# A change to a kernel

A Trainium2 kernel in raw Bass. Each change is traced through the code before it is run; then its result is given, and at the end why.

## The inputs

From the reference program:

~~~python
D_MODEL = 1024
BATCH = 1
SEQ = 512
DEPTH = 1
GRID_W = 64
HEAD_DIM_A = 128
N_Q_HEADS_A = 8
N_KV_HEADS_A = 2
ROPE_THETA = 10000.0
Q_BLOCK = 128
HEAD_DIM_B = 64
N_HEADS_PER_DIL = 4
DIL_PAIRS = ((128, 1), (512, 4), (2048, 16))
N_HEADS_B = N_HEADS_PER_DIL * len(DIL_PAIRS)
BAND_BLOCK = 64
N_REL_BUCKETS = 32
REL_MAX_DIST = 1024
D_FF = 4 * D_MODEL
D_PLE = 256
NORM_EPS = 1e-6
NEG_INF = -1e30
SPLIT_SIZES = (
    N_Q_HEADS_A * HEAD_DIM_A,
    N_KV_HEADS_A * HEAD_DIM_A,
    N_KV_HEADS_A * HEAD_DIM_A,
    N_HEADS_B * HEAD_DIM_B,
    N_HEADS_B * HEAD_DIM_B,
    N_HEADS_B * HEAD_DIM_B,
    D_MODEL,
    D_MODEL,
)
D_IN_PROJ = sum(SPLIT_SIZES)
MEM_LEN = 256
RET_HEADS = 4
RET_HEAD_DIM = 128
RET_WIDTH = RET_HEADS * RET_HEAD_DIM
DIFF_HEADS = 4
DIFF_HALF_DIM = 64
DIFF_V_DIM = 2 * DIFF_HALF_DIM
DIFF_WIDTH = DIFF_HEADS * DIFF_V_DIM
MIX_WIDTH = RET_WIDTH + DIFF_WIDTH
IN_COLS = 4 * RET_WIDTH + 3 * DIFF_WIDTH
MEM_HEADS = 4
D_FF_2 = 2816
EPS = 1e-6
def setup_inputs(seed=0):
    out = dict(first_inputs(seed))
    for name, value in second_inputs(seed + 1).items():
        if name != "x":
            out[name + "_2"] = value
    return out
def setup_inputs(seed=0):
    import zlib
    import numpy as np
    out = dict(_drawn_inputs(seed))
    spreads = {}
    factors = {'norm_mix_g': 6.079,
     'b_gate': 8.0,
     'q_norm_g': 8.0,
     'k_norm_g': 8.0,
     'norm_ple_g': 7.14,
     'norm_ffn1_2': 5.686,
     'ret_norm_2': 8.0,
     'diff_q_norm_2': 8.0,
     'diff_k_norm_2': 8.0,
     'diff_norm_2': 8.0,
     'norm_mem_q_2': 8.0,
     'norm_mem_kv_2': 8.0,
     'mem_q_norm_2': 8.0,
     'mem_k_norm_2': 8.0,
     'norm_ffn2_2': 8.0,
     'norm_out_2': 2.88}
    for name, (base, spread) in spreads.items():
        noise = np.random.default_rng([zlib.crc32(name.encode()), seed]).standard_normal(out[name].shape)
        drawn = base * np.exp(spread * noise) if base else spread * noise
        out[name] = __import__('jax').numpy.asarray(drawn.astype(out[name].dtype))
    for name, factor in factors.items():
        out[name] = (out[name] * factor).astype(out[name].dtype)
    return out
~~~

## The kernel

This version passes the check below. Parts that the changes do not touch are left out, as marked.

~~~python
import math
from contextlib import ExitStack
import concourse.bass as bass
import concourse.mybir as mybir
import numpy as np
P = 128
SEQ = 512
D = 1024
KT = D // P
F32 = mybir.dt.float32
F32R = mybir.dt.float32r
ALU = mybir.AluOpType
ACT = mybir.ActivationFunctionType
AX = mybir.AxisListType
EPS = 1e-6
NEG = -1e30
LOWEST = -3e38
HD_A = 128
HEADS_A = 8
HD_B = 64
HEADS_B = 4
LAM_INIT = 0.8 - 0.6 * math.exp(-0.3 * 0)
MEM = 256
QT = SEQ // P
STAGES = [
    ("b_proj", 18, 18), ("a_proj", 12, 12), ("gates", 16, 16), ("out_b", 2, 8), ("out_a", 8, 8), ("out", 8, 8),
    ("ff1a", 16, 16), ("ff2a", 16, 8), ("ff1b", 16, 16), ("ff2b", 16, 8), ("ple", 2, 8), ("ple_gate", 8, 8),
    ("f1in_a", 32, 32), ("f1out_a", 16, 8), ("f1in_b", 12, 12), ("f1out_b", 8, 8),
    ("ret_proj", 12, 12), ("diff_proj", 16, 16), ("mem_kv", 16, 16), ("mix_out", 8, 8),
    ("mem_q", 8, 8), ("mem_o", 8, 8),
    ("f2in_a", 32, 32), ("f2out_a", 16, 8), ("f2in_b", 12, 12), ("f2out_b", 8, 8),
]
U0, G0 = {}, {}
_u = _g = 0
for _name, _units, _outs in STAGES:
    U0[_name], G0[_name] = _u, _g
    _u += _units
    _g += _outs
UNITS = _u
RAW = 6
assert UNITS % RAW == 0
STATS = (["x0", "k0", "k1"] + [f"q{h}" for h in range(HEADS_A)] + ["mlp", "ple", "f1", "fin", "mix", "mem"])
for _h in range(4):
    if _h:
        STATS += [f"dq{_h - 1}", f"dk{_h - 1}"]
    STATS += [f"gn{_h}"]
STATS += ["dq3", "dk3"] + [f"do{h}" for h in range(4)] + [f"mk{h}" for h in range(4)]
STATS += ["memq"] + [f"mq{h}" for h in range(4)] + ["f2", "out"]
STAT = {s: i for i, s in enumerate(STATS)}
RESIDUALS = {tag: i for i, tag in enumerate(["x0", "out", "ff2b", "ple_gate", "f1out_b", "mix_out", "mem_o", "f2out_b"])}
HIDDEN0 = {"ff1a": 1, "ff1b": 17, "f1in_a": 33, "f1in_b": 49, "f2in_a": 55, "f2in_b": 71}
MUL0 = {"f1in_a": 1, "f1in_b": 17, "f2in_a": 23, "f2in_b": 39}
WIDE0 = {"dilated": 0, "full": 16, "diff": 48, "mem": 80}
TILES0 = {"dilated": 0, "full": 16, "diff": 48, "mem": 64}
GAINS = {}
_c = 0
for _name, _n in [("norm_mix_g", 8), ("norm_mlp_g", 8), ("norm_ple_g", 8), ("norm_ffn1_2", 8), ("norm_mix_2", 8),
                  ("norm_mem_q_2", 8), ("norm_mem_kv_2", 8), ("norm_ffn2_2", 8), ("norm_out_2", 8),
                  ("b_gate", 16), ("q_g", 1), ("q_rot", 1), ("k_g", 1), ("k_rot", 1), ("ret", 1), ("dq", 1), ("dk", 1),
                  ("do", 1), ("mq", 2), ("mk", 2), ("lam", 4), ("final", 8)]:
# ... lines 61 to 66 stand in the diff
SKEW1 = ROW1 - 1
W_BIAS0 = SEQ + 3
def counted(value):
    return max(value, 0) if isinstance(value, int) else value
def build(nc, wstream, xT, pT, memT, gains, mats, rope, hot, relb, decay, alibi, out):
    with ExitStack() as ctx:
        def sem(name):
# ... lines 74 to 100 stand in the diff
        h2_lo = sb(ctx, "h2_lo", [P, KT, SEQ], F32R)
        with ExitStack() as first:
            ar = sb(first, "arena1", [P, 32 * SEQ + 3084 + 1024])
        with ExitStack() as first:
            hid_hi = sb(first, "hid_hi", [P, 16, SEQ], F32R)
            hid_lo = sb(first, "hid_lo", [P, 16, SEQ], F32R)
            pw = sb(first, "pw", [P, KT, SEQ])
        with ExitStack() as first:
# ... lines 109 to 115 stand in the diff
        def blk(t, i):
            return t[:, i * SEQ:(i + 1) * SEQ]
        def z_a(i):
            return blk(ar, i)
        va_tok = ar[:, 12 * SEQ:14 * SEQ].rearrange("p (t c) -> p t c", t=QT)
        def z_b(i):
            return blk(ar, 14 + i)
        vb_tok = ar[:, 26 * SEQ:32 * SEQ].rearrange("p (g t c) -> p g t c", g=3, t=4)
        bias0 = ar[:, 32 * SEQ:32 * SEQ + 4 * W_BIAS0].rearrange("p (h c) -> p h c", h=4)
        bias12 = ar[:, 32 * SEQ + 4 * W_BIAS0:32 * SEQ + 4 * W_BIAS0 + 1024].rearrange("p (h c) -> p h c", h=4)
        ob_T = ar[:, 32 * SEQ + 3084:32 * SEQ + 3084 + 1024].rearrange("p (b t) -> p b t", b=2)
        hot_s = ar[0:33, 0:N_HOT]
        def gate_z(i):
            return blk(ar, 14 + i)
        pa = [blk(ar, 30), blk(ar, 31)]
        pt_a = ar[:, 32 * SEQ:36 * SEQ].rearrange("p (t c) -> p t c", t=QT)
        cos_t, sin_t = blk(btmp, 14), blk(btmp, 15)
        def v_raw(i):
            return blk(btmp, i)
        pS = [btmp[:, 6 * SEQ + 768 * j:6 * SEQ + 768 * (j + 1)] for j in range(2)]
        pT_b = [btmp[:, 9 * SEQ + 768 * j:9 * SEQ + 768 * (j + 1)] for j in range(2)]
        osb = [btmp[:, 12 * SEQ + 256 * j:12 * SEQ + 256 * (j + 1)] for j in range(2)]
        brow = btmp[0:4, 13 * SEQ:13 * SEQ + N_HOT]
        def a2(i):
            return ar2[:, i, :]
        rq0, rk0, rv0, dq0, dk0, dv0, dt0 = 0, 4, 8, 12, 16, 20, 24
        SD_OFF = [0, 512, 896, 1152]
        sd = ar2[:, 28:31, :].rearrange("p a b -> p (a b)")
        alibi_s = btmp[:, 12 * SEQ:16 * SEQ].rearrange("p (h c) -> p h c", h=4)
        mem_raw = ar2[:, 12:16, :].rearrange("p a b -> p (a b)").rearrange("p (k t) -> p k t", k=KT)
        pt_2 = ar2[:, 0:4, :]
        rstd_mem = ar2[:, 30, MEM:2 * MEM]
        mem_k = ar2[:, 4:8, :].rearrange("p a b -> p (a b)").rearrange("p (k t) -> p k t", k=KT)
        mem_v = ar2[:, 8:12, :].rearrange("p a b -> p (a b)").rearrange("p (k t) -> p k t", k=KT)
        mv_tok = ar2[:, 20:24, :].rearrange("p a b -> p (a b)").rearrange("p (k t) -> p k t", k=2)
        acc_t = ctx.enter_context(nc.psum_tensor("acc", [P, 2, SEQ], F32))
        sc_t = ctx.enter_context(nc.psum_tensor("sc", [P, 2, SEQ], F32))
        tp_t = ctx.enter_context(nc.psum_tensor("tp", [P, 2, SEQ], F32))
        ob = ctx.enter_context(nc.psum_tensor("ob", [P, SEQ], F32))
        st = ctx.enter_context(nc.psum_tensor("st", [P, SEQ], F32))
        acc = [acc_t[:, b, :] for b in range(2)]
        sc = [sc_t[:, b, :] for b in range(2)]
        tp = [tp_t[:, b, :] for b in range(2)]
        sc_w = sc_t[:].rearrange("p a b -> p (a b)")
        tp_w = tp_t[:].rearrange("p a b -> p (a b)")
        row_d = nc.dram_tensor("bias_rows", [4, N_HOT], F32).ap()
        skew0_d = nc.dram_tensor("bias_skew0", [4, P, ROW0], F32)
        skew1_d = nc.dram_tensor("bias_skew1", [4, 2, P, ROW1], F32)
        w_landed = [sem(f"w_landed{i}") for i in range(RAW)]
        w_rounded = sem("w_rounded")
        w_split = sem("w_split")
        w_used = sem("w_used")
        acc_read = sem("acc_read")
        x_in = [sem(f"x_in{i}") for i in range(4)]
        gain_in, mat_in, hot_in, relb_in = sem("gain_in"), sem("mat_in"), sem("hot_in"), sem("relb_in")
        stat_sum, stat_v, stat_ln, stat_exp = sem("stat_sum"), sem("stat_v"), sem("stat_ln"), sem("stat_exp")
        stat_step, stat_rstd = sem("stat_step"), sem("stat_rstd")
        hr_used = sem("hr_used")
        S = {}
        def s(name):
            if name not in S:
                S[name] = sem(name)
            return S[name]
        scores, row_max, probs = sem("scores"), sem("row_max"), sem("probs")
        row_inv, turned, turned_copy = sem("row_inv"), sem("turned"), sem("turned_copy")
        h_hi, h_lo, h_sq, h_sum = sem("h_hi"), sem("h_lo"), sem("h_sq"), sem("h_sum")
        hid_hi_done, hid_lo_done = sem("hid_hi_done"), sem("hid_lo_done")
        pair_silu, pair_mul = sem("pair_silu"), sem("pair_mul")
        def blocks0(tag):
            return KT * RESIDUALS[tag]
        def sums0(tag):
            return (KT + 1) * RESIDUALS[tag]
        STATQ_HR = [q for q in STATS if q not in ("x0", "mlp", "ple", "f1", "mix", "mem", "memq", "f2", "out")]
        HRI = {q: i for i, q in enumerate(STATQ_HR)}
        def unit(pe, u, slot, dst, xh, xl, n_k=KT, start=True, stop=True, ready=None, k0=0, k1=KT, used=1):
            for half in range(2):
                ks = [k for k in range(4 * half, 4 * half + 4) if k < n_k and k0 <= k < k1]
                if not ks:
                    continue
                pe.wait_ge(w_split, 2 * u + half + 1)
                for k in ks:
                    if ready is not None and ready[1] + k > 0:
                        pe.wait_ge(ready[0], ready[1] + k)
                    first, last = start and k == 0, stop and k == n_k - 1
                    nc.tensor.matmul(dst, w_hi[:, slot, k, :], xh[:, k, :], start=first, stop=False)
# ... lines 201 to 230 left out
        def stat_pe(pe, name, parts, waits, lhs=None, width=SEQ):
# ... lines 232 to 235 left out
            for j, part in enumerate(parts):
                m = nc.tensor.matmul(st[:, 0:width], ones if lhs is None else lhs, part,
# ... lines 238 to 270 left out
        def split_act(act, tag, n, b, hi, gname, src_wait):
            act.wait_ge(*src_wait)
            act.nop(nofuse=True)
            if hi is not None:
                nc.scalar.activation(hi[:, n, :], x[:, n, :], ACT.Identity, scale=gain[:, GAINS[gname] + n:GAINS[gname] + n + 1] if isinstance(n, int) else gain[:, bass.ds(n + GAINS[gname], 1)]).then_inc(h_hi, 1)
# ... lines 276 to 278 left out
        def split_dve(dve, tag, n, b, hi, lo, gname):
            if hi is not None:
                dve.wait_ge(h_hi, n + (blocks0(tag) + 1))
                nc.vector.scalar_tensor_tensor(lo[:, n, :], x[:, n, :], gain[:, GAINS[gname] + n:GAINS[gname] + n + 1] if isinstance(n, int) else gain[:, bass.ds(n + GAINS[gname], 1)],
# ... lines 283 to 328 left out
        def b_o_turn_pe(pe, r):
# ... lines 330 to 332 left out
            for c in range(2):
                m = nc.tensor.transpose(st[:, c * P:(c + 1) * P], osb[r % 2][:, c * P:(c + 1) * P], ident)
# ... lines 335 to 351 left out
        def mixer_b_pe(pe):
# ... lines 353 to 366 left out
            for c in range(6):
                pe.wait_ge(s("b_v"), counted(c - 1))
                for t in range(4):
                    m = nc.tensor.transpose(tp[c % 2][:, t * P:(t + 1) * P], v_of(c, t), ident)
# ... lines 371 to 373 left out
            for st_ in range(16):
# ... lines 375 to 391 left out
                for kt in range(6):
                    m = nc.tensor.transpose(tp_w[:, kt * P:(kt + 1) * P], pS[st_ % 2][:, kt * P:(kt + 1) * P], ident)
# ... lines 394 to 396 left out
        def mixer_b_act(act):
# ... lines 398 to 401 left out
            def exp(st_):
                act.wait_ge(row_max, st_ + 1)
                nc.scalar.activation(pS[st_ % 2], pS[st_ % 2], ACT.Exp, bias=nmax[:, st_ % 4:st_ % 4 + 1],
                                     accum_out=lsum[:, st_ % 4:st_ % 4 + 1]).then_inc(probs, 1)
# ... lines 406 to 421 left out
        def mixer_b_dve(dve):
            def scored(st_):
# ... lines 424 to 428 left out
                nc.vector.tensor_tensor_reduce(pS[st_ % 2][:, 0:512], sc_w[:, 0:512], bias0[:, i, 3 - r:3 - r + SEQ], 1.0,
                                               LOWEST, ALU.add, ALU.max, mx[:, 0:1]).then_inc(s("b_tt0"), 1)
                nc.vector.tensor_tensor_reduce(pS[st_ % 2][:, 512:768], sc_w[:, 512:768], bias12[:, i, :], 1.0,
                                               LOWEST, ALU.add, ALU.max, mx[:, 1:2]).then_inc(s("b_tt"), 1)
                dve.wait_ge(s("b_tt"), st_ + 1)
                nc.vector.tensor_scalar(nmax[:, st_ % 4:st_ % 4 + 1], mx[:, 0:1], mx[:, 1:2], -1.0,
                                        ALU.max, ALU.mult).then_inc(row_max, 1)
            def b_norm(st_):
                r, i = divmod(st_, 4)
                dve.wait_ge(probs, st_ + 1)
                nc.vector.reciprocal(rl[:, st_ % 4:st_ % 4 + 1], lsum[:, st_ % 4:st_ % 4 + 1]).then_inc(row_inv, 1)
# ... lines 440 to 442 left out
                nc.vector.tensor_scalar(osb[r % 2][:, i * 64:(i + 1) * 64], ob[:, i * 64:(i + 1) * 64],
                                        rl[:, st_ % 4:st_ % 4 + 1], None, ALU.mult).then_inc(s("b_on"), 1)
# ... lines 445 to 466 left out
        def rope_turn_pe(pe, j):
            pe.wait_ge(stat_v, STAT[item_stat(j)] + 1)
            nc.tensor.matmul(st[:], rotm, z_a(item(j)), start=True, stop=True).then_inc(s("a_rot"), 1)
# ... lines 470 to 489 left out
        def mixer_a_pe(pe):
            def v_turn(c):
                pe.wait_ge(acc_read, G0["a_proj"] + 12)
                pe.wait_ge(turned_copy, 16)
                for t in range(4):
                    m = nc.tensor.transpose(tp[c][:, t * P:(t + 1) * P], z_a(2 + c)[:, t * P:(t + 1) * P], ident)
# ... lines 496 to 501 left out
            def turn(h, qt):
# ... lines 503 to 506 left out
                for kt in range(QT):
                    t = nc.tensor.transpose(tp[m % 2][:, kt * P:(kt + 1) * P], pa[m % 2][:, kt * P:(kt + 1) * P], ident)
# ... lines 509 to 543 left out
        def mixer_a_act(act):
            def exp(h, qt):
# ... lines 546 to 549 left out
                nc.scalar.activation(pa[m % 2], sc[m % 2], ACT.Exp, bias=nmax[:, m % 4:m % 4 + 1],
                                     accum_out=lsum[:, m % 4:m % 4 + 1]).then_inc(probs, 1)
# ... lines 552 to 583 left out
        def mixer_a_dve(dve):
            def top(h, qt):
                m = 4 * h + qt
                dve.wait_ge(scores, WIDE0["full"] + m + 1)
                nc.vector.tensor_reduce(nmax[:, m % 4:m % 4 + 1], sc[m % 2], AX.X, ALU.max, negate=True).then_inc(row_max, 1)
            def norm(h, qt):
                m = 4 * h + qt
                dve.wait_ge(probs, WIDE0["full"] + m + 1)
                nc.vector.reciprocal(rl[:, m % 4:m % 4 + 1], lsum[:, m % 4:m % 4 + 1]).then_inc(row_inv, 1)
                dve.wait_ge(row_inv, TILES0["full"] + m + 1)
                nc.vector.tensor_scalar(pa[m % 2], pa[m % 2], rl[:, m % 4:m % 4 + 1], None, ALU.mult).then_inc(s("a_norm"), 1)
# ... lines 595 to 620 left out
        def merge_pe(pe):
            pe.wait_ge(s("m_oblo"), 2)
            for n in range(8):
                u, half, first = U0["out_b"] + n // 4, (n // 2) % 2, 4 * ((n // 2) % 2) + 2 * (n % 2)
# ... lines 625 to 627 left out
                for k in range(2):
                    nc.tensor.matmul(acc[n % 2], w_hi[:, u % 2, first + k, :], h1_hi[:, k, :], start=k == 0, stop=False)
                    nc.tensor.matmul(acc[n % 2], w_hi[:, u % 2, first + k, :], h1_lo[:, k, :], start=False, stop=False)
                    m = nc.tensor.matmul(acc[n % 2], w_lo[:, u % 2, first + k, :], h1_hi[:, k, :], start=False, stop=k == 1)
# ... lines 632 to 683 left out
        def ple_pe(pe):
            pe.wait_ge(s("p_lo"), 2)
            for n in range(8):
                u, half, first = U0["ple"] + n // 4, (n // 2) % 2, 4 * ((n // 2) % 2) + 2 * (n % 2)
# ... lines 688 to 690 left out
                for k in range(2):
                    nc.tensor.matmul(acc[n % 2], w_hi[:, u % 2, first + k, :], h2_hi[:, k, :], start=k == 0, stop=False)
                    nc.tensor.matmul(acc[n % 2], w_hi[:, u % 2, first + k, :], h2_lo[:, k, :], start=False, stop=False)
                    m = nc.tensor.matmul(acc[n % 2], w_lo[:, u % 2, first + k, :], h2_hi[:, k, :], start=False, stop=k == 1)
# ... lines 695 to 706 left out
        def ple_act(act):
            stat_act(act, "ple", rstd[:])
            for n in range(8):
# ... lines 710 to 712 left out
                nc.scalar.activation(h2_hi[:, n, :], x[:, n, :], ACT.Identity, scale=gain2[:, n:n + 1]).then_inc(h_hi, 1)
# ... lines 714 to 717 left out
        def ple_dve(dve):
# ... lines 719 to 727 left out
            for n in range(8):
# ... lines 729 to 737 left out
                nc.vector.scalar_tensor_tensor(h2_lo[:, n, :], x[:, n, :], gain2[:, n:n + 1], h2_hi[:, n, :].bitcast(F32),
# ... lines 739 to 778 left out
        def swiglu_pe(pe, f, src_tag, stat, xh, xl):
            if f == "f1":
# ... lines 781 to 783 left out
                nc.tensor.matmul(sc[0], ones, ssum[:], start=True, stop=True).then_inc(stat_sum, 1)
# ... lines 785 to 820 left out
        def d_stat_pe(pe, j):
            stat_pe(pe, d_stat_name(j), [sq[:, j % 2, :]], [(s("d_sq"), j + 1)], lhs=ones64)
        def d_v_turn_pe(pe, h):
            pe.wait_ge(s("d_vraw"), h + 1)
            for t in range(4):
                m = nc.tensor.transpose(tp[1][:, t * P:(t + 1) * P], a2(32)[:, t * P:(t + 1) * P], ident)
# ... lines 827 to 837 left out
        def d_scored_dve(dve, h, qt, m):
# ... lines 839 to 845 left out
            nc.vector.tensor_tensor_reduce(p_d[m][(e // 2) % 2][:, 0:w], sc[m][:, 0:w], alibi_s[:, h, SEQ - w:SEQ], 1.0,
                                           LOWEST, ALU.add, ALU.max, mx[:, e % 8:e % 8 + 1]).then_inc(s("d_tt"), 1)
            dve.wait_ge(s("d_tt"), e + 1)
            nc.vector.tensor_scalar(nmax[:, e % 8:e % 8 + 1], mx[:, e % 8:e % 8 + 1], -1.0, None, ALU.mult).then_inc(row_max, 1)
        def retention_pe(pe):
            pe.wait_ge(acc_read, G0["ret_proj"] + 4)
            for h in range(4):
                pe.wait_ge(s("r_v"), counted(h - 1))
                for t in range(4):
                    m = nc.tensor.transpose(tp[h % 2][:, t * P:(t + 1) * P], a2(dv0 + h)[:, t * P:(t + 1) * P], ident)
# ... lines 856 to 862 left out
            for h in range(4):
# ... lines 864 to 888 left out
                nc.tensor.matmul(tp[0], ones, tmp[:, 0, :], start=True, stop=True).then_inc(s("r_mu"), 1)
# ... lines 890 to 998 left out
        def diff_pe(pe):
# ... lines 1000 to 1005 left out
            def turn(h, qt):
# ... lines 1007 to 1010 left out
                for kt in range(qt + 1):
                    m = nc.tensor.transpose(tp[e % 2][:, kt * P:(kt + 1) * P], p_d[0][e % 2][:, kt * P:(kt + 1) * P], ident)
# ... lines 1013 to 1042 left out
        def diff_act(act):
            def exp(h, qt, m):
# ... lines 1045 to 1048 left out
                nc.scalar.activation(p, p, ACT.Exp, bias=nmax[:, e % 8:e % 8 + 1], accum_out=lsum[:, e % 8:e % 8 + 1]).then_inc(probs, 1)
# ... lines 1050 to 1084 left out
        def diff_dve(dve):
            dve.wait_ge(s("lam_ready"), 1)
            def combine(h, qt):
# ... lines 1088 to 1091 left out
                nc.vector.reciprocal(rl[:, k:k + 2], lsum[:, k:k + 2]).then_inc(row_inv, 1)
                p0, p1 = p_d[0][(e // 2) % 2][:, 0:w], p_d[1][(e // 2) % 2][:, 0:w]
                dve.wait_ge(row_inv, TILES0["diff"] + e // 2 + 1)
                nc.vector.tensor_scalar(p0, p0, rl[:, k:k + 1], None, ALU.mult).then_inc(s("d_p0"), 1)
                nc.vector.tensor_scalar(rl[:, k + 1:k + 2], rl[:, k + 1:k + 2], lam_t[:, 3:4], None, ALU.mult).then_inc(s("d_c1"), 1)
                dve.wait_ge(s("d_p0"), e // 2 + 1)
                dve.wait_ge(s("d_c1"), e // 2 + 1)
                nc.vector.scalar_tensor_tensor(p0, p1, rl[:, k + 1:k + 2], p0, ALU.mult, ALU.add).then_inc(s("d_a"), 1)
# ... lines 1100 to 1134 left out
        def mv_turn_pe(pe, pair):
# ... lines 1136 to 1138 left out
            for c in range(2):
                for t in range(2):
                    m = nc.tensor.transpose(tp[pair % 2][:, t * 256 + c * P:t * 256 + (c + 1) * P],
                                            mem_v[:, 2 * pair + c, t * P:(t + 1) * P], ident)
# ... lines 1143 to 1185 left out
        def mem_pe(pe):
# ... lines 1187 to 1202 left out
            def turn(h, qt):
# ... lines 1204 to 1207 left out
                for kt in range(2):
                    t = nc.tensor.transpose(tp[m % 2][:, kt * P:(kt + 1) * P], a2(28 + m % 2)[:, kt * P:(kt + 1) * P], ident)
# ... lines 1210 to 1254 left out
        def mem_act(act):
# ... lines 1256 to 1261 left out
            def exp(h, qt):
# ... lines 1263 to 1265 left out
                nc.scalar.activation(a2(28 + m % 2)[:, 0:MEM], sc[m % 2][:, 0:MEM], ACT.Exp, bias=nmax[:, m % 4:m % 4 + 1],
                                     accum_out=lsum[:, m % 4:m % 4 + 1]).then_inc(probs, 1)
# ... lines 1268 to 1270 left out
                act.wait_ge(s("n_pv"), 2 * h)
                nc.scalar.copy(pt_2[:, 0:2, qt * P:(qt + 1) * P], tp[m % 2][:, 0:MEM].rearrange("p (t c) -> p t c", t=2)).then_inc(turned_copy, 1)
            def high(h, c):
                act.wait_ge(s("n_pv"), 2 * h + c + 1)
                nc.scalar.copy(h2_hi[:, 2 * h + c, :], (ob, st)[c][:]).then_inc(s("n_hi"), 1)
            q_sq(0)
            q_sq(1)
            stat_act(act, "mq0", hr[:])
            exp(0, 0)
            exp(0, 1)
            for h in range(4):
                if h < 3:
                    q_sq(2 * h + 2)
                    q_sq(2 * h + 3)
                exp(h, 2)
                copy_pt(h, 0)
                exp(h, 3)
                copy_pt(h, 1)
                if h < 3:
                    stat_act(act, f"mq{h + 1}", hr[:])
                copy_pt(h, 2)
                copy_pt(h, 3)
                if h < 3:
                    exp(h + 1, 0)
                    exp(h + 1, 1)
                high(h, 0)
                high(h, 1)
            residual_act(act, "mem_o", h1_hi, "norm_ffn2_2")
        def mem_dve(dve):
            stat_dve(dve, "memq", rstd[:], D)
            def q_norm(h):
                stat_dve(dve, f"mq{h}", hr[:], 256)
                for c in range(2):
                    z = a2(12 + 2 * h + c)
                    nc.vector.scalar_tensor_tensor(z, z, g_col("mq", c), hr[:], ALU.mult, ALU.mult).then_inc(s("mq_done"), 1)
                dve.wait_ge(s("mq_done"), 2 * h + 2)
                dve.sem_inc(hr_used, 1)
            def top(h, qt):
                m = 4 * h + qt
                dve.wait_ge(scores, WIDE0["mem"] + m + 1)
                nc.vector.tensor_reduce(nmax[:, m % 4:m % 4 + 1], sc[m % 2][:, 0:MEM], AX.X, ALU.max, negate=True).then_inc(row_max, 1)
            def norm(h, qt):
                m = 4 * h + qt
                dve.wait_ge(probs, WIDE0["mem"] + m + 1)
                nc.vector.reciprocal(rl[:, m % 4:m % 4 + 1], lsum[:, m % 4:m % 4 + 1]).then_inc(row_inv, 1)
                dve.wait_ge(row_inv, TILES0["mem"] + m + 1)
                p = a2(28 + m % 2)[:, 0:MEM]
                nc.vector.tensor_scalar(p, p, rl[:, m % 4:m % 4 + 1], None, ALU.mult).then_inc(s("n_norm"), 1)
            def low(h, c):
                dve.wait_ge(s("n_hi"), 2 * h + c + 1)
                nc.vector.tensor_tensor(h2_lo[:, 2 * h + c, :], (ob, st)[c][:], h2_hi[:, 2 * h + c, :].bitcast(F32), ALU.subtract).then_inc(s("n_lo"), 1)
            scaled1(dve, "mem_q", 0, a2(12))
            scaled1(dve, "mem_q", 1, a2(13))
            q_norm(0)
            scaled1(dve, "mem_q", 2, a2(14))
            top(0, 0)
            top(0, 1)
            for h in range(4):
                norm(h, 0)
                norm(h, 1)
                if 2 * h + 3 < 8:
                    scaled1(dve, "mem_q", 2 * h + 3, a2(12 + 2 * h + 3))
                top(h, 2)
                top(h, 3)
                norm(h, 2)
                norm(h, 3)
                if h < 3:
                    q_norm(h + 1)
                if 2 * h + 4 < 8:
                    scaled1(dve, "mem_q", 2 * h + 4, a2(12 + 2 * h + 4))
                if h < 3:
                    top(h + 1, 0)
                    top(h + 1, 1)
                low(h, 0)
                low(h, 1)
            residual_dve(dve, "mem_o", 1.0, 1, h1_hi, h1_lo, "norm_ffn2_2")
        block = ctx.enter_context(nc.Block())
        @block.sync
        def _(sp):
            sp.dma_start(gain[:], gains).then_inc(gain_in, 16)
# ... lines 1351 to 1357 stand in the diff
            sp.dma_start(relb_s[0:32, :], relb).then_inc(relb_in, 16)
            for j in range(4, RAW):
                sp.dma_start(w_raw[:, j], wstream[j]).then_inc(w_landed[j], 16)
            with sp.Fori(1, UNITS // RAW) as i:
                for j in range(RAW):
                    sp.wait_ge(w_split, 2 * RAW * i + 2 * (j - RAW) + 2)
                    sp.dma_start(w_raw[:, j], wstream[RAW * i + j]).then_inc(w_landed[j], 16)
            for n in range(KT):
                sp.wait_ge(s("y_done"), n + 1)
                sp.dma_start(out[:, n, :], x[:, n, :]).then_inc(s("stored"), 16)
            sp.wait_ge(s("stored"), 16 * KT)
        def split_unit(pool, i, j):
            raw, slot = j, j % 2
            for half in range(2):
                ks = slice(4 * half, 4 * half + 4)
                if half == 0:
                    pool.wait_ge(w_landed[raw], 16 * i + 16)
                    pool.nop(nofuse=True)
                pool.wait_ge(w_used, counted(2 * RAW * i + 2 * j + half - 3))
                pool.nop(nofuse=True)
                nc.gpsimd.tensor_scalar(w_hi[:, slot, ks, :], w_raw[:, raw, ks, :], 1.0, 0.0, ALU.mult, ALU.add).then_inc(w_rounded, 1)
                pool.wait_ge(w_rounded, 2 * RAW * i + 2 * j + half + 1)
                nc.gpsimd.tensor_tensor(w_lo[:, slot, ks, :], w_raw[:, raw, ks, :], w_hi[:, slot, ks, :].bitcast(F32),
                                        ALU.subtract).then_inc(w_split, 1)
        @block.gpsimd
        def _(pool):
            for j in range(RAW):
                split_unit(pool, 0, j)
            with pool.Fori(1, UNITS // RAW) as i:
                for j in range(RAW):
                    split_unit(pool, i, j)
        @block.tensor
        def _(pe):
            out1(pe, "b_proj", 0, 0, h1_hi, h1_lo, ready=(h_lo, blocks0("x0") + 1))
            pe.wait_ge(s("relb_one"), 1)
            pe.wait_ge(relb_in, 16)
# ... lines 1394 to 1400 stand in the diff
                m = nc.tensor.matmul(sc[g][0:4, 0:ROW1], relb_s[:, 4 + 4 * g:8 + 4 * g],
                                     hot_s[:, ROW0 + g * ROW1:ROW0 + (g + 1) * ROW1], start=True, stop=True)
            m.then_inc(s("row_made"), 1)
            out1(pe, "b_proj", 1, 1, h1_hi, h1_lo)
            out_loop(pe, "b_proj", 2, 18, h1_hi, h1_lo)
            pe.wait_ge(s("row_copied"), 4)
            pe.wait_ge(s("lam_prod"), 1)
            nc.tensor.matmul(sc[1][:, 0:2], ones, lam_t[:, 0:2], start=True, stop=True).then_inc(s("lam_sum"), 1)
            pe.wait_ge(s("lam_exp"), 1)
            mixer_b_pe(pe)
            mixer_a_pe(pe)
            merge_pe(pe)
            out1(pe, "out", 0, 0, h1_hi, h1_lo, ready=(s("m_lo"), 1))
            out1(pe, "out", 1, 1, h1_hi, h1_lo)
            out_loop(pe, "out", 2, 8, h1_hi, h1_lo)
            normed_pe(pe, "ff1a", "mlp", "out", h2_hi, h2_lo, 16)
            out2(pe, "ff2a", hid_hi, hid_lo, HIDDEN0["ff1a"])
            out_loop(pe, "ff1b", 0, 16, h2_hi, h2_lo)
            out2(pe, "ff2b", hid_hi, hid_lo, HIDDEN0["ff1b"])
            ple_pe(pe)
            swiglu_pe(pe, "f1", "ple_gate", "f1", h2_hi, h2_lo)
            normed_pe(pe, "ret_proj", "mix", "f1out_b", h1_hi, h1_lo, 12)
            retention_pe(pe)
            pe.wait_ge(s("mem_lo"), 8)
            diff_pe(pe)
            mix_out_pe(pe)
            mem_pe(pe)
            swiglu_pe(pe, "f2", "mem_o", "f2", h1_hi, h1_lo)
            stat_pe(pe, "out", [ssum[:]], [(h_sum, sums0("f2out_b") + KT + 1)])
        @block.scalar
        def _(act):
            ln_exp_tables()
            for count in (hid_hi_done, pair_silu, s("relu_sq")):
                act.sem_inc(count, 1)
            act.wait_ge(gain_in, 16)
            for n in range(KT):
                act.wait_ge(x_in[n // 2], 16)
                nc.scalar.activation(h1_hi[:, n, :], x[:, n, :], ACT.Identity, scale=g_col("norm_mix_g", n)).then_inc(h_hi, 1)
            for n in range(KT):
                split_act(act, "x0", n, n % 2, None, None, (x_in[n // 2], 16))
            act.wait_ge(s("row_made"), 1)
            nc.scalar.copy(brow[:, 0:SEQ], sc[0][0:4, :]).then_inc(s("row_copied"), 1)
            act.wait_ge(s("row_made"), 2)
            nc.scalar.copy(brow[:, SEQ:2 * SEQ], sc[1][0:4, :]).then_inc(s("row_copied"), 1)
            stat_act(act, "x0", rstd[:])
            act.wait_ge(s("row_made"), 3)
            for g in range(2):
                nc.scalar.copy(brow[:, ROW0 + g * ROW1:ROW0 + (g + 1) * ROW1], sc[g][0:4, 0:ROW1]).then_inc(s("row_copied"), 1)
            act.wait_ge(s("row_copied"), 4)
            act.dma_start(row_d, brow).then_inc(s("row_out"), 16)
            act.wait_ge(s("row_out"), 16)
            act.dma_start(btmp[:, 14 * SEQ:16 * SEQ], rope).then_inc(s("rope_in"), 16)
            for h in range(4):
                act.dma_start(skew0_d[h], bass.AP(row_d.tensor, h * N_HOT, [[0, P], [1, ROW0]])).then_inc(s("rows_rep"), 16)
                act.dma_start(skew1_d[h].rearrange("g p n -> p g n"),
                              bass.AP(row_d.tensor, h * N_HOT + ROW0, [[0, P], [ROW1, 2], [1, ROW1]])).then_inc(s("rows_rep"), 16)
            act.wait_ge(s("rows_rep"), 16 * 8)
            for h in range(4):
                act.dma_start(bias0[:, h, :], bass.AP(skew0_d, h * P * ROW0 + 508, [[SKEW0, P], [1, W_BIAS0]])).then_inc(s("bias_in"), 16)
                for g in range(2):
                    act.dma_start(bias12[:, h, g * P:(g + 1) * P],
                                  bass.AP(skew1_d, (2 * h + g) * P * ROW1 + P - 1, [[SKEW1, P], [1, P]])).then_inc(s("bias_in"), 16)
            act.wait_ge(s("lam_sum"), 1)
            nc.scalar.activation(lam_t[:, 0:2], sc[1][:, 0:2], ACT.Exp).then_inc(s("lam_exp"), 1)
            mixer_b_act(act)
            mixer_a_act(act)
            merge_act(act)
            residual_act(act, "out", h2_hi, "norm_mlp_g")
            stat_act(act, "mlp", rstd[:])
            relu2_act(act, "ff1a", 16)
            relu2_act(act, "ff1b", 16)
            p_split_act(act)
            residual_act(act, "ff2b", h1_hi, "norm_ple_g")
            ple_act(act)
            swiglu_act(act, "f1", "f1", h1_hi, "norm_mix_2")
            stat_act(act, "mix", rstd[:])
            mem_in_act(act)
            retention_act(act)
            diff_act(act)
            mix_out_act(act)
# ... lines 1481 to 1484 left out
        def _(dve):
            nc.vector.memset(relb_s[32:33, :], 1.0).then_inc(s("relb_one"), 1)
# ... lines 1487 to 1493 left out
            nc.vector.tensor_tensor(gain2[:], gain[:, f:f + KT], gain[:, f1:f1 + KT], ALU.mult).then_inc(s("gain2_done"), 1)
            for name, cols, scale in (("q_g", 2, HD_A ** -0.5), ("dq", 1, 64 ** -0.5), ("mq", 2, 256 ** -0.5),
                                      ("do", 1, 1.0 - LAM_INIT)):
                col = GAINS[name]
                nc.vector.tensor_scalar(gain[:, col:col + cols], gain[:, col:col + cols], scale, None,
                                        ALU.mult).then_inc(s("gain_scaled"), 1)
            dve.wait_ge(s("gain_scaled"), 4)
            nc.vector.tensor_tensor(lam_t[:, 0:2], gain[:, c:c + 2], gain[:, c + 2:c + 4], ALU.mult).then_inc(s("lam_prod"), 1)
# ... lines 1502 to 1513 left out
            nc.vector.tensor_tensor(lam_t[:, 2:3], lam_t[:, 1:2], lam_t[:, 0:1], ALU.subtract).then_inc(s("lam_diff"), 1)
            dve.wait_ge(s("lam_diff"), 1)
            nc.vector.tensor_scalar(lam_t[:, 3:4], lam_t[:, 2:3], LAM_INIT, None, ALU.subtract).then_inc(s("lam_ready"), 1)
# ... lines 1517 to 1601 left out
    b = blocks(w)
    b = b.reshape(b.shape[0], P, 2, KT, P).transpose(0, 2, 1, 3, 4).reshape(-1, P, KT, P)
    dst[u:u + len(b)] = b
    return u + len(b)
def fill_pairs(dst, u, w1, w3):
    a, b = blocks(w1), blocks(w3)
    n = len(a)
    dst[u:u + 2 * n:2] = a
    dst[u + 1:u + 2 * n:2] = b
    return u + 2 * n
def weight_stream(v):
    dst = np.zeros((UNITS, P, KT, P), np.float32)
    w = v["w_in"][0]
    u = 0
    u = fill(dst, u, w[:, 3072:3840])
    u = fill(dst, u, w[:, 1536:2304])
    u = fill(dst, u, w[:, 2304:3072])
    u = fill(dst, u, w[:, 1024:1536])
    u = fill(dst, u, w[:, 0:1024])
    u = fill(dst, u, w[:, 3840:5888])
    u = fill_short(dst, u, v["w_out_b"][0])
    u = fill(dst, u, v["w_out_a"][0])
    u = fill(dst, u, v["w_out"][0])
    for half in range(2):
        u = fill(dst, u, v["w_ff1"][0][:, 2048 * half:2048 * half + 2048])
        u = fill_long(dst, u, v["w_ff2"][0][2048 * half:2048 * half + 2048])
    u = fill_short(dst, u, v["w_ple"][0])
    u = fill(dst, u, v["w_ple_gate"][0])
    def swiglu(u, f):
        w1, w3, w2 = v[f + "_w1_2"][0], v[f + "_w3_2"][0], v[f + "_w2_2"][0]
        u = fill_pairs(dst, u, w1[:, :2048], w3[:, :2048])
        u = fill_long(dst, u, w2[:2048])
        u = fill_pairs(dst, u, w1[:, 2048:], w3[:, 2048:])
        return fill(dst, u, w2[2048:])
    u = swiglu(u, "ffn1")
    w = v["w_in_2"][0]
    u = fill(dst, u, w[:, 1024:1536])
    u = fill(dst, u, w[:, 0:1024])
    for h in range(4):
        for c in (1536, 2048, 2560, 3072):
            u = fill(dst, u, w[:, c + h * P:c + (h + 1) * P])
    w = v["mem_w_kv_2"][0]
    for h in range(4):
        for c in (0, 1024):
            u = fill(dst, u, w[:, c + 256 * h:c + 256 * h + 256])
    u = fill(dst, u, v["w_out_2"][0])
    u = fill(dst, u, v["mem_w_q_2"][0])
    u = fill(dst, u, v["mem_w_o_2"][0])
    u = swiglu(u, "ffn2")
    assert u == UNITS
    return dst
def gain_table(v):
    t = np.zeros((P, N_GAINS), np.float32)
    def put(name, a):
        a = a.reshape(-1, P).T
        t[:, GAINS[name]:GAINS[name] + a.shape[1]] = a
    for name in ("norm_mix_g", "norm_mlp_g", "norm_ple_g", "norm_ffn1_2", "norm_mix_2", "norm_mem_q_2", "norm_mem_kv_2",
                 "norm_ffn2_2", "norm_out_2", "b_gate"):
        put(name, v[name])
    swap = np.arange(P) ^ 32
    q, k = v["q_norm_g"].reshape(P), v["k_norm_g"].reshape(P)
    put("q_g", q)
    put("q_rot", q[swap])
    put("k_g", k)
    put("k_rot", k[swap])
    put("final", v["final_norm_g"])
    put("ret", v["ret_norm_2"])
    put("dq", np.concatenate([v["diff_q_norm_2"].reshape(-1)] * 2))
    put("dk", np.concatenate([v["diff_k_norm_2"].reshape(-1)] * 2))
    put("do", v["diff_norm_2"])
    put("mq", v["mem_q_norm_2"])
    put("mk", v["mem_k_norm_2"])
    c = GAINS["lam"]
    for j, name in enumerate(("lambda_q1_2", "lambda_q2_2", "lambda_k1_2", "lambda_k2_2")):
        t[:64, c + j] = v[name].reshape(-1)
    return t
def feature_major(a):
    t, f = a.shape
    return np.ascontiguousarray(a.T.reshape(f // P, P, t).transpose(1, 0, 2))
def kernel(**inputs):
# ... lines 1682 to 1688 stand in the diff
        "pT": feature_major(v["p"][0, 0]),
        "memT": feature_major(v["mem_2"][0]),
        "gains": gain_table(v),
        "mats": matrices(),
        "rope": rope_tables().reshape(P, 2 * SEQ),
        "hot": position_tables(),
        "relb": np.ascontiguousarray(v["rel_bias"]),
        "decay": decay_tables(),
        "alibi": alibi_tables(),
    }
    args = [nc.dram_tensor("in_" + k, a.shape, F32, kind="ExternalInput").ap() for k, a in arrays.items()]
    args.append(nc.dram_tensor("out_y", (P, KT, SEQ), F32, kind="ExternalOutput").ap())
    build(nc, *args)
    r = run_bass_kernel_spmd(nc, [{"in_" + k: a for k, a in arrays.items()}], core_ids=[0])
    y = r.results[0]["out_y"]
    return np.ascontiguousarray(y.transpose(1, 0, 2).reshape(D, SEQ).T).reshape(1, SEQ, D)
~~~

## The check

Each version is built for the chip and then run in the instruction-level simulator with its race detector on. The run must end, and the outputs must be finite and agree with the reference within bounds. A version can fail by a data race, a semaphore race, a deadlock, NaN or inf, wrong values, a read of memory that it has not written, or a refusal by the build. The simulator fills memory that was never written with NaN and refuses most reads of bytes that still belong to an earlier tile.

## Change 1, to the kernel above

~~~diff
--- before.py
+++ after.py
@@ -61,6 +61,7 @@
     GAINS[_name] = _c
     _c += _n
 N_GAINS = _c
+LINE_PAD = 16
 ROW0, ROW1 = 1024, 256
 N_HOT = ROW0 + 2 * ROW1
 SKEW0 = ROW0 - 4
@@ -74,27 +75,28 @@
             return ctx.enter_context(nc.semaphore(name))
         def sb(stack, name, shape, dt=F32):
             return stack.enter_context(nc.sbuf_tensor(name, shape, dt))
+        gain = sb(ctx, "gain", [P, N_GAINS])
+        gain2 = sb(ctx, "gain2", [P, KT])
+        nmax = sb(ctx, "nmax", [P, 8])
+        mx = sb(ctx, "mx", [P, 8])
+        lsum = sb(ctx, "lsum", [P, 8])
+        rl = sb(ctx, "rl", [P, 8])
+        lam_t = sb(ctx, "lam_t", [P, 8])
+        relb_s = sb(ctx, "relb_s", [33, 12])
+        mat_a = sb(ctx, "mat_a", [P, 2, P])
+        sb(ctx, "to_line", [P, LINE_PAD])
         x = sb(ctx, "x", [P, KT, SEQ])
         h1_hi = sb(ctx, "h1_hi", [P, KT, SEQ], F32R)
         h1_lo = sb(ctx, "h1_lo", [P, KT, SEQ], F32R)
         w_raw = sb(ctx, "w_raw", [P, RAW, KT, P])
         w_hi = sb(ctx, "w_hi", [P, 2, KT, P], F32R)
         w_lo = sb(ctx, "w_lo", [P, 2, KT, P], F32R)
-        gain = sb(ctx, "gain", [P, N_GAINS])
-        mat = sb(ctx, "mat", [P, 4, P])
         rstd = sb(ctx, "rstd", [P, SEQ])
         hr = sb(ctx, "hr", [P, SEQ])
         ssum = sb(ctx, "ssum", [P, SEQ])
         vb = sb(ctx, "vb", [P, SEQ])
-        gain2 = sb(ctx, "gain2", [P, KT])
         sq = sb(ctx, "sq", [P, 2, SEQ])
         tmp = sb(ctx, "tmp", [P, 3, SEQ])
-        nmax = sb(ctx, "nmax", [P, 8])
-        mx = sb(ctx, "mx", [P, 8])
-        lsum = sb(ctx, "lsum", [P, 8])
-        rl = sb(ctx, "rl", [P, 8])
-        lam_t = sb(ctx, "lam_t", [P, 8])
-        relb_s = sb(ctx, "relb_s", [33, 12])
         with ExitStack() as first:
             btmp = sb(first, "btmp", [P, 16 * SEQ])
         h2_hi = sb(ctx, "h2_hi", [P, KT, SEQ], F32R)
@@ -109,7 +111,8 @@
             ar2 = sb(first, "arena2", [P, 33, SEQ])
             mem_hi = sb(first, "mem_hi", [P, KT, MEM], F32R)
             mem_lo = sb(first, "mem_lo", [P, KT, MEM], F32R)
-        ident, ones, ones64, rotm = (mat[:, i, :] for i in range(4))
+            mat_b = sb(first, "mat_b", [P, 2, P])
+        ident, ones, ones64, rotm = mat_a[:, 0, :], mat_a[:, 1, :], mat_b[:, 0, :], mat_b[:, 1, :]
         def g_col(name, i=0):
             c = GAINS[name]
             return gain[:, c + i:c + i + 1]
@@ -1351,7 +1354,8 @@
             sp.dma_start(w_raw[:, 0], wstream[0]).then_inc(w_landed[0], 16)
             for j in range(4):
                 sp.dma_start(x[:, 2 * j:2 * j + 2, :], xT[:, 2 * j:2 * j + 2, :]).then_inc(x_in[j], 16)
-            sp.dma_start(mat[:], mats).then_inc(mat_in, 16)
+            sp.dma_start(mat_a[:], mats[:, 0:2, :]).then_inc(mat_in, 16)
+            sp.dma_start(mat_b[:], mats[:, 2:4, :]).then_inc(mat_in, 16)
             for j in range(1, 4):
                 sp.dma_start(w_raw[:, j], wstream[j]).then_inc(w_landed[j], 16)
             sp.dma_start(hot_s, hot).then_inc(hot_in, 16)
@@ -1394,7 +1398,7 @@
             pe.wait_ge(hot_in, 16)
             for j in range(2):
                 nc.tensor.matmul(sc[j][0:4, :], relb_s[:, 0:4], hot_s[:, j * SEQ:(j + 1) * SEQ], start=True, stop=True).then_inc(s("row_made"), 1)
-            pe.wait_ge(mat_in, 16)
+            pe.wait_ge(mat_in, 32)
             stat_pe(pe, "x0", [ssum[:]], [(h_sum, sums0("x0") + KT + 1)])
             pe.wait_ge(s("row_copied"), 2)
             for g in range(2):
@@ -1682,7 +1686,7 @@
     import concourse.bacc as bacc
     from concourse.bass_utils import run_bass_kernel_spmd
     v = {k: np.asarray(a) for k, a in inputs.items()}
-    nc = bacc.Bacc("TRN2", target_bir_lowering=False, num_devices=1, dynamic_dma_scratch_size=1024)
+    nc = bacc.Bacc("TRN2", target_bir_lowering=False, num_devices=1, dynamic_dma_scratch_size=128)
     arrays = {
         "wstream": weight_stream(v),
         "xT": feature_major(v["x"][0]),
~~~

### Trace

1. The diff, hunk by hunk.
 - Constants: `LINE_PAD = 16` is new.
 - Allocations: `gain`, `gain2`, `nmax`, `mx`, `lsum`, `rl`, `lam_t` and `relb_s` move ahead of `x`. `mat` [P, 4, P] goes; `mat_a` [P, 2, P] and an unnamed-in-Python `to_line` [P, 16] come.
 - Arena: `mat_b` [P, 2, P] is allocated in the stack of `arena2`, after `mem_lo`. `ident, ones` now view `mat_a`; `ones64, rotm` view `mat_b`.
 - Sync queue: one load of `mats` becomes two, both on `mat_in`.
 - Tensor queue: `pe.wait_ge(mat_in, 16)` becomes 32.
 - Host: `dynamic_dma_scratch_size` goes from 1024 to 128.

2. The moved small tensors. Their names, shapes and dtypes are unchanged: `gain` [P, N_GAINS], `relb_s` [33, 12], the rest [P, 8]. All stay on `ctx` and are allocated before the first scoped group, so none shares bytes with a scoped arena. N_GAINS is 9 × 8 + 16 + 8 × 1 + 2 + 2 + 4 + 8 = 112. Their writers are still the gains load, the relb load, `memset(relb_s[32:33, :], 1.0)` and the vector ops. Only addresses change, and no access uses a literal SBUF address; the explicit `bass.AP` offsets are all into DRAM tensors `row_d`, `skew0_d`, `skew1_d`.

3. Does `mat_b` share bytes with something live for the whole kernel? It sits in a scoped block whose memory is given back, as `btmp` is given back before `h2_hi` and `h2_lo`. The three scoped groups after `h2_lo` start at one base. In 4-byte words per partition:
 - `arena1`: 32 × 512 + 3084 + 1024 = 20492.
 - `hid_hi` + `hid_lo` + `pw`: 8192 + 8192 + 4096 = 20480.
 - `arena2` + `mem_hi` + `mem_lo`: 16896 + 2048 + 2048 = 20992.
 So `mat_b` covers words 20992 to 21247 from that base. The longest other group ends at 20492, 500 words lower; padding of a few tens of bytes does not bridge that. No SBUF allocation follows the block in the printed lines; `acc`, `sc`, `tp`, `ob`, `st` are PSUM. Thus the early load of `mat_b` is not overwritten by `hot_s`, `z_a`, the hidden activations or the memory tensors.

4. Can an arena view run past its end into `mat_b`? `ob_T` ends at 32 × 512 + 3084 + 1024 = 20492, exactly the end of `ar`. `a2(32)` is the last of 33 blocks, ending at 16896. `pw` ends at 20480. `mem_lo` is [P, 8, 256] and ends at 20992, the word before `mat_b`. None crosses.

5. Space, in words per partition.
 - `x`, `h1_hi`, `h1_lo`: 12288. `w_raw`: 6144. `w_hi`, `w_lo`: 4096. Running: 22528.
 - `rstd`, `hr`, `ssum`, `vb`: 2048. `sq`: 1024. `tmp`: 1536. Running: 27136.
 - Small ones: 112 + 8 + 40 + 12 = 172. Running: 27308.
 - `mat_a` 256 and `to_line` 16: 27580.
 - `h2_hi`, `h2_lo`: 8192, where `btmp` also fits exactly (16 × 512). Running: 35772.
 - Longest scoped group: 20992 + 256 = 21248. Total 57020.
 That is 228080 bytes. With 128 bytes of scratch it is 228208, against the 224 KiB active size the Trainium skill gives in "SBUF — State Buffer", 229376. The earlier layout had 57004 words, 228016 bytes, plus 1024, so 229040. The new sum is 832 bytes lower, with about 1,000 bytes free, and rounding `relb_s` from 48 to 64 bytes changes nothing material.

6. Could the 128-byte scratch starve a DMA? The scratch holds rings for software-generated descriptors; "DMA: Bandwidth & Descriptors" in the Trainium skill ties those to DMAs issued from GpSimd. The printed pool block issues `tensor_scalar` and `tensor_tensor` in `split_unit` and no DMA. All DMAs printed are `sp.dma_start` or `act.dma_start`, whose descriptors are hardware generated. Whether the builder accepts 128 as a size is not printed; the Trainium skill does not state a minimum.

7. The two loads. `mats` was copied whole into a [P, 4, P] tile, so `mats[:, 0:2, :]` and `mats[:, 2:4, :]` are [128, 2, 128], matching the destinations. Plane 0 goes to `ident`, 1 to `ones`, 2 to `ones64` (`mat_b[:, 0, :]`), 3 to `rotm` (`mat_b[:, 1, :]`): the old order `mat[:, i, :]` for i = 0..3. All are F32, as before.

8. Can the wait pass with one load incomplete? Each load adds 16, so `mat_in` ends at 32. The skill's DMA page warns that two loads sharing a semaphore make intermediate counts meaningless, so 16 could be a mixture of partial increments. The wait is for 32, the full sum, reachable only when both have landed. No printed line clears the semaphore or waits on it at 16. No wait on the sync queue precedes the two loads, so 32 is always reached.

9. Who reads the matrices before that wait? Before it, the tensor queue runs `out1(pe, "b_proj", 0, ...)` on weights and `h1_*`, and two row matmuls on `relb_s` and `hot_s`. The first reader is `stat_pe(pe, "x0", ...)` with `ones`, just after it. `ident`, `ones64` and `rotm` appear only later on the same queue: `rope_turn_pe`, `d_stat_pe`, and the transposes. Some bodies are left out; the printed uses are all tensor-engine operands.

10. Operand legality. Each view is [128, 128] with unit inner step, starting at partition 0 and at whole 4-byte words. `to_line` is never read, so its unwritten bytes cannot surface as NaN.

11. Forecast. The riskiest access is `ones64`/`rotm` in reclaimed arena memory; 20992 against 20492 keeps it private, and the 32 wait covers its load. The remaining uncertainty is the builder's view of a 128-byte scratch. The version is expected to pass.

Verdict before the run: it passes the check (chance of passing: 88 in 100).

### Result

The version passed the check. It also gave the right result on a Trainium2 chip.

## Why change 1 passed

A near version failed with a data race:

~~~text
RaceCondition: Single-core race (core 0)
WRITE(arena1) without proper synchronization with prior op WRITE(mat_b) that updates mat_in to 32, but this WRITE only waited on mat_in >= 0. Both are SDMA packets (numbered per (queue, engine) ring, over the whole run, in the order their producers registered them): prior is packets on HWDGE queue of SP (qSPDynamicHW) engines 0,1,2,3,4,5,6,7,8,9,10,11,12,13,14,15 (#7 on engine 0); current is packets on HWDGE queue of SP (qSPDynamicHW) engines 0,1,2,3,4,5,6,7,8,9,10 (#11 on engine 0): the two DMAs spray these bytes over their engines differently (or the simulator does not know which engine move [cut]
[cut]
~~~

From that version to this one:

~~~diff
--- before.py
+++ after.py
@@ -112,5 +112,5 @@
             mem_hi = sb(first, "mem_hi", [P, KT, MEM], F32R)
             mem_lo = sb(first, "mem_lo", [P, KT, MEM], F32R)
-        mat_b = sb(ctx, "mat_b", [P, 2, P])
+            mat_b = sb(first, "mat_b", [P, 2, P])
         ident, ones, ones64, rotm = mat_a[:, 0, :], mat_a[:, 1, :], mat_b[:, 0, :], mat_b[:, 1, :]
         def g_col(name, i=0):
~~~

The riskiest spot is the address of `mat_b`. It is the last allocation in the third scoped group after `h2_lo`, behind `arena2`, `mem_hi` and `mem_lo`: 16896 + 2048 + 2048 = 20992 words past the base shared by the three groups. The longest other group, `arena1`, ends at 32 × 512 + 3084 + 1024 = 20492. So `ones64` and `rotm`, loaded at the start, are overwritten by neither `hot_s` nor any later arena view. `pe.wait_ge(mat_in, 32)` makes the first reader wait for both loads.

The near version differs in one line, `mat_b = sb(ctx, "mat_b", [P, 2, P])`, placed after the block has given its memory back. The allocation then likely lands at that base, on the first 256 words of `arena1`, where `hot_s = ar[0:33, 0:N_HOT]` lies. The message names exactly that pair: the WRITE of `mat_b` and a later WRITE of `arena1`. Counted on the sync queue from 0, they are DMAs 7 and 11, the second `mats` load and the `hot` load. The latter waited on `mat_in >= 0`.

The deciding rule comes from the code's scoped stacks and the message: memory released by a stack is reused. The skill's DMA page adds that DMAs on one queue are not ordered.

The trace in hindsight. Step 3 decided it: `mat_b` begins 500 words above the end of `arena1`, and the near version's race confirms that the reclaimed bytes were the danger. Step 2 has one false phrase: "Their writers are still the gains load, the relb load" and "the vector ops". The scalar engine also writes two of those tensors: `lsum` through `accum_out=lsum[...]`, and `lam_t[:, 0:2]` through `ACT.Exp`. The verdict is unaffected.

Recounting gives the same totals: 57020 words, 228080 bytes, 228208 with scratch, about 1,000 free. Step 6 left open whether the builder accepts a scratch of 128; the simulator pass shows that the build does, and the separate chip run that the chip result is right. Step 9 rests partly on left-out bodies, as it states.

To carry over. When a long-lived tensor is placed beside arenas that share memory through scoped stacks, check which stack holds it and where it ends up in words against every other group at that base. A constant loaded early must share no bytes that they write while it is still needed: it can lie before the base, like `mat_a` here, or beyond the other groups, like `mat_b`.
